# A change to a kernel

A Trainium2 kernel in raw Bass. Each change is traced through the code before it is run; then its result is given, and at the end why.

## The inputs

From the reference program:

~~~python
D_MODEL = 1024
BATCH = 1
SEQ = 1024
DEPTH = 1
DEC_BATCH = 1
DEC_SEQ = 64
PAST_LEN = 512
CHUNK = 64
D_MIX = D_MODEL
POOL_WINDOWS = (2, 4, 8, 16)
POOL_GROUPS = len(POOL_WINDOWS)
POOL_WIDTH = D_MIX // 2
POOL_GROUP_DIM = POOL_WIDTH // POOL_GROUPS
POOL_HIST = max(POOL_WINDOWS) - 1
SB_WIDTH = D_MIX - POOL_WIDTH
SB_HEAD_DIM = 64
SB_HEADS = SB_WIDTH // SB_HEAD_DIM
QBLOCK = 128
N_GROUPS = 4
EXPERTS_PER_GROUP = 4
N_EXPERTS = N_GROUPS * EXPERTS_PER_GROUP
TOP_K = 2
D_EXPERT = D_MODEL // 4
ALPHA = (2 * DEPTH) ** 0.25
BETA = (8 * DEPTH) ** -0.25
LN_EPS = 1e-5
kernel_name = "hybrid_pool_stickbreak_hmoe_stream_step"
_drawn_inputs = setup_inputs
def setup_inputs(seed: int = 0) -> dict:
    key = jax.random.key(seed)
    ks = jax.random.split(key, 24)
    def nrm(k, shape, scale=1.0):
        return jax.random.normal(k, shape, jnp.float32) * scale
    d = D_MODEL
    col_scale = jnp.concatenate([
        jnp.full((POOL_WIDTH,), BETA, jnp.float32),
        jnp.ones((2 * SB_WIDTH,), jnp.float32),
        jnp.full((SB_WIDTH,), BETA, jnp.float32)])
    return {
        'x_prompt': nrm(ks[0], (BATCH, SEQ, d)),
        'x_sample': nrm(ks[1], (DEC_BATCH, DEC_SEQ, d)),
        'c_prompt': nrm(ks[2], (BATCH, d)),
        'c_sample': nrm(ks[3], (DEC_BATCH, d)),
        'cache_k': nrm(ks[4], (DEPTH, DEC_BATCH, PAST_LEN, SB_HEADS, SB_HEAD_DIM)),
        'cache_v': nrm(ks[5], (DEPTH, DEC_BATCH, PAST_LEN, SB_HEADS, SB_HEAD_DIM), BETA),
        'state_pool': nrm(ks[6], (DEPTH, DEC_BATCH, POOL_HIST, POOL_WIDTH), BETA),
        'w_mod': nrm(ks[7], (DEPTH, d, 6 * d), 0.1 * d ** -0.5),
        'b_mod': nrm(ks[8], (DEPTH, 6 * d), 0.02),
        'w_in': nrm(ks[9], (DEPTH, d, POOL_WIDTH + 3 * SB_WIDTH), d ** -0.5) * col_scale,
        'w_pool': nrm(ks[10], (DEPTH, POOL_GROUPS, POOL_GROUP_DIM, POOL_GROUP_DIM), POOL_GROUP_DIM ** -0.5),
        'pool_scale': 1.0 + nrm(ks[11], (DEPTH, POOL_WIDTH), 0.1),
        'w_out': nrm(ks[12], (DEPTH, D_MIX, d), BETA * D_MIX ** -0.5),
        'ln1_g': 1.0 + nrm(ks[13], (DEPTH, d), 0.05),
        'ln1_b': nrm(ks[14], (DEPTH, d), 0.02),
        'ln2_g': 1.0 + nrm(ks[15], (DEPTH, d), 0.05),
        'ln2_b': nrm(ks[16], (DEPTH, d), 0.02),
        'w_group': nrm(ks[17], (DEPTH, d, N_GROUPS), d ** -0.5),
        'b_group': nrm(ks[18], (DEPTH, N_GROUPS), 0.01),
        'w_router': nrm(ks[19], (DEPTH, d, N_EXPERTS), d ** -0.5),
        'b_router': nrm(ks[20], (DEPTH, N_EXPERTS), 0.01),
        'w_up': nrm(ks[21], (DEPTH, N_EXPERTS, d, 2 * D_EXPERT), d ** -0.5),
        'w_down': nrm(ks[22], (DEPTH, N_EXPERTS, D_EXPERT, d), BETA * D_EXPERT ** -0.5),
    }
def setup_inputs(seed=0):
    import zlib
    import numpy as np
    out = dict(_drawn_inputs(seed))
    spreads = {}
    factors = {'cache_k': 5.884,
     'cache_v': 2.904,
     'state_pool': 3.453,
     'ln2_b': 2.859,
     'b_group': 6.268,
     'b_router': 26.479}
    for name, (base, spread) in spreads.items():
        noise = np.random.default_rng([zlib.crc32(name.encode()), seed]).standard_normal(out[name].shape)
        drawn = base * np.exp(spread * noise) if base else spread * noise
        out[name] = __import__('jax').numpy.asarray(drawn.astype(out[name].dtype))
    for name, factor in factors.items():
        out[name] = (out[name] * factor).astype(out[name].dtype)
    return out
~~~

## The kernel

This version passes the check below. Parts that the changes do not touch are left out, as marked.

~~~python
from contextlib import ExitStack, contextmanager
import concourse.bass as bass
from concourse import mybir
ALU = mybir.AluOpType
ACT = mybir.ActivationFunctionType
AX_X = mybir.AxisListType.X
F32 = mybir.dt.float32
F32R = mybir.dt.float32r
BF16 = mybir.dt.bfloat16
I32 = mybir.dt.int32
P = 128
D = 1024
KC = D // P
SEQ, DEC = 1024, 64
NT = SEQ + DEC
PT = SEQ // P
TILES = PT + 1
# ... lines 18 to 27 left out
HIST = 15
EPS = 1e-5
ALPHA = 2.0 ** 0.25
FC = 16
CH = [(0, 364), (364, 364), (728, 362)]
HALF = 728
GROUPS = [(0, 2), (2, 4), (4, 6), (6, 9)]
NG, EPG, NE = 4, 4, 16
DE = 256
SLOT_TILES = (2 * NT - NE) // P + NE
SLOT_TILES_MIN = -(-2 * NT // P)
# ... lines 39 to 45 stand in the diff
def one_room(nc, ctx, shape, *tensors):
# ... lines 47 to 55 left out
def rooms(nc, ctx, *tensors):
    out = []
    for n, (name, shape, dt) in enumerate(tensors):
        guard = nc.sbuf_tensor(name, shape, dt)
        if n < len(tensors) - 1:
            out.append(guard.__enter__())
            guard.__exit__(None, None, None)
        else:
            out.append(ctx.enter_context(guard))
    return out
class Tally:
    def __init__(self, sem):
        self.sem, self.n, self.turns = sem, 0, 0
# ... lines 69 to 77 left out
    before = {t: t.n for t in per}
# ... lines 79 to 86 left out
def build(nc, x_prompt, x_sample, c_prompt, c_sample, cache_k, cache_v, state_pool,
# ... lines 88 to 90 left out
    def dram(name, shape, dt=F32):
        return nc.dram_tensor(name, shape, dt, kind="Internal").ap()
# ... lines 93 to 99 stand in the diff
        ident = osb("ident", [P, P])
# ... lines 101 to 106 stand in the diff
                 osb("tri", [P, P], BF16), osb("ones", [P, P], BF16), osb("tokrow", [P, 1]), osb("tokcol", [P, TILES], BF16),
                 osb("spare_row", [P, 1])]
        with ExitStack() as mid:
            proj = mid.enter_context(nc.sbuf_tensor("proj", [P, FC, NT], F32))
            utail = mid.enter_context(nc.sbuf_tensor("utail", [P, 4, 2, HIST], F32))
# ... lines 112 to 116 left out
            vprev = mid.enter_context(nc.sbuf_tensor("vprev", [P, 4], F32))
# ... lines 118 to 127 stand in the diff
            w_pool, pool_scale, w_group, w_router, b_group, b_router, cache_v):
    with ExitStack() as ctx:
        def sb(name, shape, dt=F32):
            return ctx.enter_context(nc.sbuf_tensor(name, shape, dt))
        def sem(name):
            return ctx.enter_context(nc.semaphore(name))
# ... lines 134 to 142 left out
        bias = sb("bias", [P, 2, 2])
# ... lines 144 to 176 left out
        IDENT, MODB, CONSTS = 2, 4, 7
# ... lines 178 to 265 left out
            def then(ins):
                step.inc(ins)
                pool.wait_ge(pool_step, step.n)
# ... lines 269 to 456 left out
            def then(ins):
                step.inc(ins)
                dve.wait_ge(a_dve, step.now)
# ... lines 460 to 582 left out
ORDER = (PT,) + tuple(range(PT))
# ... lines 584 to 613 left out
POOL_BESIDE = {
    0: "w1:0 w2:0 w1:1 w2:1 w1:2 w2:2 w1:3 w2:3 w1:4 w2:4 w1:5 w2:5 w1:6 w2:6 w1:7 w2:7 w1:8 w2:8",
# ... lines 616 to 622 stand in the diff
    nu = len(units)
    with ExitStack() as ctx:
        def sb(name, shape, dt=F32):
            return ctx.enter_context(nc.sbuf_tensor(name, shape, dt))
        def sem(name):
            return ctx.enter_context(nc.semaphore(name))
# ... lines 629 to 639 left out
        zeros = sb("zeros", [P, P])
        vlast = sb("vlast", [P, 4, TILES])
# ... lines 642 to 648 stand in the diff
        hi_flat = hi_room[:, :, :].rearrange("p a b -> p (a b)")
# ... lines 650 to 672 left out
        tail_turned, tail_copied, dv_ready, old_ready, dv_turned, dv_copied = map(
            sem, ("tail_turned", "tail_copied", "dv_ready", "old_ready", "dv_turned", "dv_copied"))
# ... lines 675 to 681 stand in the diff
        mix_done, mix_copied, xb_loaded, b_dve = map(sem, ("mix_done", "mix_copied", "xb_loaded", "b_dve"))
        summed, squared, var_ready, rstd_ready = [
            [sem(f"{what}_{of}") for of in ("x1", "hn2")] for what in ("summed", "squared", "var_ready", "b_rstd_ready")]
        res_ready, x1_ready, hn2_ready, x1_stored, hn2_stored = map(
            sem, ("res_ready", "x1_ready", "hn2_ready", "x1_stored", "hn2_stored"))
        h_turned, h_copied, logits_done, logits_copied = map(sem, ("h_turned", "h_copied", "logits_done", "logits_copied"))
        POOL_PIECES = ((0, 512), (512, 512), (SEQ, DEC))
# ... lines 689 to 695 stand in the diff
        tail_bank = {step: n % 8 for n, step in enumerate(tail_steps)}
        def bank(step, n):
# ... lines 698 to 755 left out
        def _(pool):
            pool.memset(mask[:, :], 0.0).then_inc(b_const, 1)
            pool.wait_ge(b_const, 1)
            pool.affine_select(out=mask[:, 512 - P:512], in_=mask[:, 512 - P:512], compare_op=ALU.is_gt, fill=1.0, base=0,
                               pattern=[[-1, P]], channel_multiplier=1).then_inc(b_const, 1)
# ... lines 761 to 770 stand in the diff
            count_up(prio[:, :], [[-1, EPG]], EPG, 0)
            count_up(tiota[:, :], [[1, TC]], 0, 0)
# ... lines 773 to 777 left out
            pool.memset(ones[:, :], 1.0).then_inc(b_const, 1)
            pool.wait_ge(b_const, CONSTS + 1)
            pool.affine_select(out=tri[:, :], in_=ones[:, :], compare_op=ALU.is_gt, fill=0.0, base=0,
                               pattern=[[1, P]], channel_multiplier=-1)
            def power(of, n):
                r = rows(ORDER[n])
                pool.wait_ge(var_ready[of], n + 1)
# ... lines 785 to 791 stand in the diff
                for g in range(4):
                    mm = pe.transpose(psum[0:HIST, 4 + b, g * P:(g + 1) * P], utail[:, g, b, :], ident[:, :])
# ... lines 794 to 1041 left out
        def _(dve):
            step_ = Tally(b_dve)
            gained = {}
            def then(ins):
                step_.inc(ins)
                dve.wait_ge(b_dve, step_.n)
# ... lines 1048 to 1110 left out
            def centre(of, n):
                r = rows(ORDER[n])
                dve.tensor_scalar(mean[of][0:r, n:n + 1], sums[of][0:r, n:n + 1], -1.0 / D, None, ALU.mult)
                dve.tensor_scalar(mean32[of][0:r, n:n + 1], sums[of][0:r, n:n + 1], -1.0 / (32 * D), None, ALU.mult).then_inc(summed[of], 1)
# ... lines 1115 to 1158 left out
                dve.tensor_tensor(logits[0:r, ORDER[n], :], bank("R", n)[0:r, 0:NLOG], blog[0:r, :], ALU.add).then_inc(logits_copied, 1)
            for u in range(nu + LAG + 1):
# ... lines 1161 to 1170 left out
                for step, n in beside(DVE_BESIDE, u):
# ... lines 1172 to 1188 left out
                    elif step in ("B1", "B2"):
# ... lines 1190 to 1196 stand in the diff
            return ctx.enter_context(nc.sbuf_tensor(name, shape, dt))
        def sem(name):
            return ctx.enter_context(nc.semaphore(name))
        NW = 3
# ... lines 1201 to 1203 left out
        UP, DN = KC * 2 * DE, 2 * D
        WE = UP + DN
# ... lines 1206 to 1212 stand in the diff
        sg = sb("sg", [P, DE])
# ... lines 1214 to 1216 left out
        minus = sb("minus", [P, P], F32R)
# ... lines 1218 to 1231 left out
        gates = sb("gates", [P, TILES, 2])
# ... lines 1233 to 1239 stand in the diff
        sv = sb("sv", [P, TILES, NE])
        slotf = sb("slotf", [P, TILES, 2])
        slots = sb("slots", [P, TILES, 2], I32)
        posi = sb("posi", [P, TILES, 2], I32)
        sti = sb("sti", [P, TILES, 2], I32)
# ... lines 1245 to 1258 stand in the diff
        tab = sb("tab", [P, TC], I32)
# ... lines 1260 to 1266 left out
        ids = sb("ids", [P, TC], I32)
        idst = sb("idst", [P, 2], I32)
        idsy = sb("idsy", [P, 2], I32)
        spare = sb("spare", [P, P])
        sums = sb("sums", [P, TILES])
        mean = sb("mean", [P, TILES])
# ... lines 1273 to 1277 left out
        assert (NE - 2) % NW == 2 and (NE - 1) % NW == 0
# ... lines 1279 to 1293 stand in the diff
        down_loaded = [sem(f"down_loaded{s}") for s in range(NW)]
        first_hi, up_ready, down_ready = map(sem, ("first_hi", "up_ready", "down_ready"))
        gathered = [sem("gathered0"), sem("gathered1")]
        idst_ready = sem("idst_ready")
        minus_ready, x_turned, xh_copied, x_lowed, x_ready = map(sem, ("minus_ready", "x_turned", "xh_copied", "x_lowed", "x_ready"))
# ... lines 1299 to 1310 stand in the diff
        def wide(ap, n):
# ... lines 1312 to 1314 left out
        def _(sp):
            def tiles_to(e):
                return sp.value_load(cumi[0:1, e:e + 1], min_val=1, max_val=SLOT_TILES + 1)
            def load(e):
                s, at = e % NW, e % NW * WE
# ... lines 1320 to 1334 left out
                sp.dma_start(we_raw[:, at + UP:at + WE].rearrange("p (k n) -> p k n", k=2), dn).then_inc(down_loaded[s], 16)
# ... lines 1336 to 1341 left out
                load(e)
# ... lines 1343 to 1371 stand in the diff
                    sp.wait_ge(finished, j + 1)
                else:
                    sp.wait_ge(normed, TILES)
                sp.dma_start(dst, x1[j][0:rows(j)]).then_inc(out_stored2, 16)
            sp.wait_ge(out_stored2, 16 * TILES)
        @block.vector
        def _(dve):
            step = Tally(r_dve)
            def then(ins):
                step.inc(ins)
                dve.wait_ge(r_dve, step.n)
# ... lines 1383 to 1452 left out
            def split(e, n):
# ... lines 1454 to 1463 left out
                dve.tensor_tensor(we_lo[:, a:b], raw, we_hi[:, a:b].bitcast(F32), ALU.subtract).then_inc(ready, 1)
# ... lines 1465 to 1469 left out
            for n in range(3):
# ... lines 1471 to 1483 stand in the diff
            split(0, 0)
# ... lines 1485 to 1523 stand in the diff
            dve.wait_ge(normed, TILES - 1)
            dve.scalar_tensor_tensor(out=last[0:r], in0=last[0:r], scalar=rs[0:r, TILES - 1:TILES], in1=l2b[0:r],
                                     op0=ALU.mult, op1=ALU.add).then_inc(normed, 1)
        @block.gpsimd
# ... lines 1528 to 1541 stand in the diff
                    pool.wait_ge(x_turned, turned)
                pool.indirect_dma_start(xg[:, t % 2, :], None, hn2_d, bass.IndirectOffsetOnAxis(ids[:, t:t + 1], 0)).then_inc(gathered[t % 2], 16)
            def fetch(s, named):
# ... lines 1545 to 1554 stand in the diff
                if turned is not None:
                    pool.wait_ge(act_turned, turned)
                pool.wait_ge(act_mid, t + 1)
                pool.tensor_tensor(actv[:, :], sg[:, :], au[:, DE:2 * DE], ALU.mult).then_inc(act_ready, 1)
# ... lines 1559 to 1565 left out
            less = pool.value_load(ntile[0:1, 0:1], min_val=SLOT_TILES_MIN // 2 - 1, max_val=SLOT_TILES // 2 - 2)
            with pool.Fori(1, less + 1) as i:
# ... lines 1568 to 1589 stand in the diff
                pool.tensor_scalar(var[0:r, j:j + 1], var[0:r, j:j + 1], 1.0 / D, EPS, ALU.mult, ALU.add).then_inc(d_vare, 1)
                pool.wait_ge(d_vare, j + 1)
                pool.tensor_tensor(rs[0:r, j:j + 1], var[0:r, j:j + 1], mhalf[0:r, 0:1], ALU.pow).then_inc(d_rstd, 1)
            def offset(j):
                r = rows(j)
                pool.wait_ge(normed, j + 1)
                pool.tensor_tensor(x1[j][0:r], x1[j][0:r], l2b[0:r], ALU.add).then_inc(finished, 1)
            power(0)
            for j in range(1, TILES):
                power(j)
# ... lines 1600 to 1606 stand in the diff
                if e == 1:
                    act.wait_ge(r_shift, 2)
                    act.activation(l2[:, :, :], l2[:, :, :], ACT.Exp).then_inc(r_exp, 1)
                for n, (lo, hi, loaded) in enumerate(((0, UP // 2, up_loaded[e][0]), (UP // 2, UP, up_loaded[e][1]), (UP, WE, down_loaded[e]))):
                    if e * 3 + n < BY_ACT:
                        a, b = e * WE + lo, e * WE + hi
                        act.wait_ge(loaded, 16)
                        act.activation(we_hi[:, a:b], we_raw[:, a:b], ACT.Copy).then_inc(first_hi, 1)
# ... lines 1615 to 1634 left out
            def low_act(t):
                act.wait_ge(at_lowed, t + 1)
                src = psum[:, 3, 0:2 * P].rearrange("p (k c) -> p k c", c=P)
                act.activation(at_lo[:, :, :], src, ACT.Copy).then_inc(at_ready, 1)
            def swish(t, free):
                act.wait_ge(up_done, t + 2)
                if free is not None:
# ... lines 1642 to 1654 stand in the diff
            high_first(1)
# ... lines 1656 to 1667 left out
            less = act.value_load(ntile[0:1, 0:1], min_val=SLOT_TILES_MIN // 2 - 1, max_val=SLOT_TILES // 2 - 2)
            with act.Fori(1, less + 1) as i:
                for s in range(2):
# ... lines 1671 to 1673 left out
                    low_x(t + 1, 1 - s)
# ... lines 1675 to 1699 stand in the diff
                act.wait_ge(gained, j + 1)
                act.wait_ge(d_rstd, j + 1)
                act.activation(x1[j][0:r], x1[j][0:r], ACT.Copy, scale=rs[0:r, j:j + 1]).then_inc(normed, 1)
# ... lines 1703 to 1707 left out
        def _(pe):
# ... lines 1709 to 1720 left out
            def by_slot(bank, lo, hi):
                for t in range(TILES):
                    r = rows(t)
                    for c in range(2):
                        mm = pe.matmul(psum[:, bank, 0:(hi - lo) * TC], onp[0:r, t, c, :],
                                       ont[0:r, t, c, lo:hi, :].rearrange("p n t -> p (n t)"),
                                       start=(t == 0 and c == 0), stop=(t == PT and c == 1))
                mm.then_inc(r_counts, 1)
# ... lines 1729 to 1769 left out
            def places(t):
                both = pe.value_load(tab[0:1, bass.ds(t, 1)], min_val=0, max_val=4095)
                return [(v & 15, nc.s_assert_within(pe.snap(((v >> 4) & 3) * WE), 0, (NW - 1) * WE,
                                                    skip_runtime_bounds_check_because=MADE_SO)) for v in (both & 63, both >> 6)]
            def up(t, s, place, copied, between):
# ... lines 1775 to 1779 left out
                for k in range(KC):
                    if isinstance(t, int) and t == 0 and k % (KC // 2) == 0:
                        pe.wait_ge(x_ready, 1 + k // (KC // 2))
                    if k % (KC // 2) == 0:
                        pe.wait_ge(up_ready, e * 2 + (1 + k // (KC // 2)))
                    for x, w in ((x_hi, we_hi), (x_hi, we_lo), (x_lo, we_hi)):
                        mm = pe.matmul(psum[:, 2, :], x[:, s, k, :], w[:, bass.ds(at + k * 2 * DE, 2 * DE)],
                                       start=(k == 0 and x is x_hi and w is we_hi), stop=(k == KC - 1 and x is x_lo))
# ... lines 1788 to 1794 stand in the diff
                if copied is not None:
                    pe.wait_ge(y_copied, copied)
                for k in range(2):
                    for x, w in ((at_hi, we_hi), (at_hi, we_lo), (at_lo, we_hi)):
# ... lines 1799 to 1805 stand in the diff
# ... lines 1806 to 1817 left out
# ... lines 1818 to 1824 stand in the diff
            up(1, 1, second, 1, step1)
            down(0, first, None)
            less = pe.value_load(ntile[0:1, 0:1], min_val=SLOT_TILES_MIN // 2 - 1, max_val=SLOT_TILES // 2 - 2)
# ... lines 1828 to 1840 left out
            with pe.Fori(1, less + 1) as i:
                for s in range(2):
# ... lines 1843 to 1886 stand in the diff
_OUTS = [(1, SEQ, D), (1, DEC, D), (1, 1, SEQ, HEADS, DH), (1, 1, SEQ, HEADS, DH), (1, 1, HIST, 512),
# ... lines 1888 to 1898 left out
    for i, shape in enumerate(_OUTS):
# ... lines 1900 to 1903 left out
~~~

## The check

Each version is built for the chip and then run in the instruction-level simulator with its race detector on. The run must end, and the outputs must be finite and agree with the reference within bounds. A version can fail by a data race, a semaphore race, a deadlock, NaN or inf, wrong values, a read of memory that it has not written, or a refusal by the build. The simulator fills memory that was never written with NaN and refuses most reads of bytes that still belong to an earlier tile. The race detector takes semaphore waits and drains, with what follows from them, as order. Queue order serves between TensorE's matmuls and transposes, except in the row-tile case below; on another engine it does not order a compute instruction's write after an earlier compute instruction's read, whatever the distance. It also counts as data races, when nothing orders them, two engines on one PSUM bank and 32-partition quadrant, reads included; two matmuls from different row tiles of one tiling mode into one bank and quadrant; and two Pool instructions in which different Q7 cores both read or both write the same 16 partitions, the cores being counted from each operand's start partition. A wait on an engine's compute instruction covers its earlier compute instructions. Most reads of SBUF or PSUM bytes last written under another tensor's name are refused, padding included.

## Change 1, to the kernel above

~~~diff
--- before.py
+++ after.py
@@ -39,7 +39,7 @@
 NSLOT = SLOT_TILES * P
 NLOG = NG + NE
 TC = SLOT_TILES + 4
-FF_ROWS = NT + P
+LATE = 2
 MASKED = -1.0e30
 def rows(i):
     return P if i < PT else DEC
@@ -93,7 +93,7 @@
     mod_d = dram("mod_d", [2, NMOD])
     x1_d = dram("x1_d", [NT, D])
     hn2_d = dram("hn2_d", [NT + P, D])
-    ff_d = dram("ff_d", [2 * FF_ROWS, D])
+    ff_d = dram("ff_d", [NT + P, D])
     with ExitStack() as outer:
         def osb(name, shape, dt=F32):
             return outer.enter_context(nc.sbuf_tensor(name, shape, dt))
@@ -101,6 +101,7 @@
         psum = outer.enter_context(nc.psum_tensor("psum", [P, 8, 512], F32))
         logits = osb("logits", [P, TILES, NLOG])
         mhalf = osb("mhalf", [P, 16])
+        mean_x1 = mhalf[:, 1:1 + TILES]
         with nc.sbuf_tensor("exs", [P, 2, HIST + DEC], F32) as exs:
             pass
         fixed = [osb("prio", [P, EPG]), osb("tiota", [P, TC], BF16), osb("tstart", [P, TC]), osb("ciota", [P, P], BF16),
@@ -118,10 +119,10 @@
             block_a(nc, ident, mhalf, psum, proj, utail, exs, mod_d, x_prompt, x_sample, c_prompt,
                     c_sample, w_mod, b_mod, w_in, state_pool, old_room, cache_k, wp, psc, wgr, blog, vprev,
                     w_pool, pool_scale, w_group, w_router, b_group, b_router, cache_v)
-            block_b(nc, ident, mhalf, psum, proj, utail, logits, fixed, mod_d, x1_d, hn2_d, x_prompt,
+            block_b(nc, ident, mhalf, psum, proj, utail, logits, fixed, mean_x1, mod_d, x1_d, hn2_d, ff_d, x_prompt,
                     x_sample, cache_v, old_room, wp, psc, wgr, blog, vprev, w_out, ln1_g, ln1_b,
                     k_prompt, v_prompt, pool_prompt, k_sample, v_sample, pool_sample)
-        block_c(nc, ident, mhalf, psum, logits, fixed, mod_d, x1_d, hn2_d, ff_d, w_up, w_down, ln2_g, ln2_b,
+        block_c(nc, ident, mhalf, psum, logits, fixed, mean_x1, mod_d, x1_d, hn2_d, ff_d, w_up, w_down, ln2_g, ln2_b,
                 y_prompt, y_sample)
 def block_a(nc, ident, mhalf, psum, proj, utail, exs, mod_d, x_prompt, x_sample, c_prompt, c_sample,
             w_mod, b_mod, w_in, state_pool, stage, cache_k, wp, psc, wgr, blog, vprev,
@@ -616,7 +617,7 @@
 }
 def beside(table, u):
     return [(step.split(":")[0], int(step.split(":")[1])) for step in table.get(u, "").split()]
-def block_b(nc, ident, mhalf, psum, proj, utail, logits, fixed, mod_d, x1_d, hn2_d, x_prompt, x_sample,
+def block_b(nc, ident, mhalf, psum, proj, utail, logits, fixed, mean_x1, mod_d, x1_d, hn2_d, ff_d, x_prompt, x_sample,
             cache_v, old_room, wp, psc, wgr, blog, vprev, w_out, ln1_g, ln1_b,
             k_prompt, v_prompt, pool_prompt, k_sample, v_sample, pool_sample):
     units = attention_units()
@@ -642,7 +643,7 @@
         edge = sb("edge", [P, 4, 2])
         sums = [sb("sums_x1", [P, TILES]), sb("sums_hn2", [P, TILES])]
         mean32 = [sb("mean32_x1", [P, TILES]), sb("mean32_hn2", [P, TILES])]
-        mean = [sb("mean_x1", [P, TILES]), sb("mean_hn2", [P, TILES])]
+        mean = [sb("mean_res", [P, TILES]), mean_x1]
         var = [sb("var_x1", [P, TILES]), sb("var_hn2", [P, TILES])]
         rs = [sb("rs_x1", [P, TILES]), sb("rs_hn2", [P, TILES])]
         vT = proj[:, 12:16, :]
@@ -675,7 +676,7 @@
         wo_loaded = [sem("wo_loaded0"), sem("wo_loaded1")]
         wo_hi_ready, wo_split, mix_hi_ready, mix_lo_ready = map(sem, ("wo_hi_ready", "wo_split", "mix_hi_ready", "mix_lo_ready"))
         rows_in, g1_in, sc2_in = map(sem, ("rows_in", "g1_in", "sc2_in"))
-        b_const, spare_zeroed = map(sem, ("b_const", "spare_zeroed"))
+        b_const, rows_zeroed = map(sem, ("b_const", "rows_zeroed"))
         pool_mixed, pool_copied = map(sem, ("pool_mixed", "pool_copied"))
         z_done, stay_ready, left_ready, a_turned, aT_copied, pv_done, att_copied = map(
             sem, ("z_done", "stay_ready", "left_ready", "a_turned", "aT_copied", "pv_done", "att_copied"))
@@ -689,7 +690,7 @@
         gather_made = 1
         sample_units = sum(u[0] == PT for u in units)
         EVEN = 112
-        CACHE_LOADS, EARLY_STORES, CONSTS = 16 * 4, 16 * (TILES + 2), 5
+        CACHE_LOADS, EARLY_STORES, CONSTS = 16 * 4, 16 * (TILES + 2), 6
         ACT_TILES, DVE_TILES = TILES // 2, TILES - TILES // 2
         block = ctx.enter_context(nc.Block())
         tail_steps = beside(PE_BESIDE, nu + LAG)
@@ -761,10 +762,11 @@
             pool.memset(v_sh[0:1, 0, :], 0.0).then_inc(b_const, 1)
             pool.memset(zeros[:, :], 0.0).then_inc(b_const, 1)
             pool.memset(logits[:, PT, :], 0.0).then_inc(b_const, 1)
+            pool.memset(mean_x1[:, :], 0.0).then_inc(b_const, 1)
             pool.wait_ge(rows_in, 16 * 5)
             pool.wait_ge(b_const, CONSTS)
             pool.dma_start(hn2_d[NT:NT + P, :].rearrange("p (k n) -> p k n", n=P),
-                           zeros[:, None, :].broadcast_to([P, KC, P])).then_inc(spare_zeroed, 16)
+                           zeros[:, None, :].broadcast_to([P, KC, P])).then_inc(rows_zeroed, 16)
             prio, tiota, tstart, ciota, tri, ones, tokrow, tokcol, spare_row = fixed
             def count_up(dst, pattern, base, down):
                 pool.iota(dst, pattern, base=base, channel_multiplier=down, allow_small_or_imprecise_dtypes=True)
@@ -785,7 +787,11 @@
                 pool.tensor_tensor(rs[of][0:r, n:n + 1], var[of][0:r, n:n + 1], mhalf[0:r, 0:1], ALU.pow).then_inc(rstd_ready[of], 1)
             for step, n in beside(POOL_BESIDE, 0):
                 power(0 if step == "w1" else 1, n)
-            pool.wait_ge(spare_zeroed, 16)
+                if n == 0 and step == "w2":
+                    for dst in (ff_d[0:SEQ, :].rearrange("(p a) (b n) -> p (a b) n", p=P, n=P),
+                                ff_d[SEQ:NT, :].rearrange("(p a) (b n) -> p (a b) n", p=DEC, n=P)):
+                        pool.dma_start(dst, zeros[0:dst.shape[0], None, :].broadcast_to(list(dst.shape))).then_inc(rows_zeroed, 16)
+            pool.wait_ge(rows_zeroed, 48)
         @block.tensor
         def _(pe):
             for b in range(2):
@@ -1190,7 +1196,7 @@
                         shift_up(int(step[1]) - 1, n)
                     else:
                         copy_logits(n)
-def block_c(nc, ident, mhalf, psum, logits, fixed, mod_d, x1_d, hn2_d, ff_d, w_up, w_down, ln2_g, ln2_b,
+def block_c(nc, ident, mhalf, psum, logits, fixed, mean_x1, mod_d, x1_d, hn2_d, ff_d, w_up, w_down, ln2_g, ln2_b,
             y_prompt, y_sample):
     with ExitStack() as ctx:
         def sb(name, shape, dt=F32):
@@ -1206,7 +1212,9 @@
         we_rows, we_hi = one_room(nc, ctx, [P, NW * WE], ("we_rows", F32), ("we_hi", F32R))
         we_raw, we_lo = one_room(nc, ctx, [P, NW * WE], ("we_raw", F32), ("we_lo", F32R))
         xg = sb("xg", [P, 2, D])
-        x_parts = sb("x_parts", [P, 4, KC, P], F32R)
+        late_y, x_parts = rooms(nc, ctx, ("late_y", [P, 4, D], F32), ("x_parts", [P, 4, KC, P], F32R))
+        late_hi = [x_parts[:, 2 + k].rearrange("p k c -> p (k c)") for k in range(LATE)]
+        late_lo = [x_parts[:, k].rearrange("p k c -> p (k c)") for k in range(LATE)]
         x_hi, x_lo = x_parts[:, 0:2], x_parts[:, 2:4]
         onp, yst = rooms(nc, ctx, ("onp", [P, TILES, 2, P], BF16), ("yst", [P, 2, D], F32))
         au = sb("au", [P, 2 * DE])
@@ -1233,7 +1241,16 @@
         gate_parts = [sb(f"gate_part{n}", [P, TILES, 2], BF16) for n in range(3)]
         both = sb("both", [P, TILES, NE], BF16)
         prio, tiota, tstart, ciota, tri, ones, tokrow, tokcol, spare_row = fixed
-        one_row = sb("one_row", [1, P])
+        late_ids = sb("late_ids", [P, LATE], I32)
+        late_gate = sb("late_gate", [P, LATE])
+        late_idf = sb("late_idf", [P, LATE])
+        late_own = sb("late_own", [P, LATE])
+        late_other = sb("late_other", [P, LATE])
+        late_at = sb("late_at", [P, LATE, TILES])
+        late_sum = sb("late_sum", [P, LATE])
+        late_mean = sb("late_mean", [P, LATE])
+        from_x1 = sb("from_x1", [P, TILES])
+        alpha = sb("alpha", [P, P])
         needi = sb("needi", [P, NE], I32)
         cum = sb("cum", [P, NE])
         base = sb("base", [P, NE])
@@ -1245,14 +1262,8 @@
         posb = sb("posb", [P, TILES, 2], BF16)
         stb = sb("stb", [P, TILES, 2], BF16)
         ahead = sb("ahead", [P, TILES, 2], BF16)
-        odd = sb("odd", [P, TILES, 2], I32)
-        upper = sb("upper", [P, TILES, 2])
-        upshift = sb("upshift", [P, TILES, 2], BF16)
-        shift_row = sb("shift_row", [P, TC])
-        idsf = sb("idsf", [P, TC])
-        out_ids = sb("out_ids", [P, TC], I32)
-        ont = sb("ont", [P, TILES, 2, 7, TC], BF16)
-        onf = ont[:, :, :, 6, :]
+        ont, late_places = rooms(nc, ctx, ("ont", [P, TILES, 2, 6, TC], BF16), ("late_places", [P, LATE, TILES, P], F32R))
+        onf = ont[:, :, :, 5, :]
         cmp = xg[:, 0, 0:TC * NE].rearrange("p (t e) -> p t e", e=NE)
         gslot = sb("gslot", [P, TC])
         texpf = sb("texpf", [P, TC])
@@ -1279,15 +1290,15 @@
         def tiles_in(buf, slot, n):
             return [buf[:, slot * WE + q * D:slot * WE + (q + 1) * D] for q in range(n)]
         x1 = tiles_in(we_raw, 1, 6) + tiles_in(we_rows, 1, 6)[3:]
-        l2g_row = tiles_in(we_rows, 1, 1)[0][0:1, :]
-        ff_low = tiles_in(we_raw, 2, 6) + tiles_in(we_rows, 2, 3)
-        l2b, g2s, g2p = tiles_in(we_rows, 2, 6)[3:]
-        ff_up = tiles_in(we_raw, 0, 6) + tiles_in(we_rows, 0, 3)
+        g2p, g2s, l2g = tiles_in(we_rows, 1, 3)
+        ff = tiles_in(we_raw, 2, 6) + tiles_in(we_rows, 2, 3)
+        l2b = tiles_in(we_rows, 2, 4)[3]
+        late_scale = [xg[:, k, :] for k in range(LATE)]
+        LATE_BANK = (4, 6)
         def pair(bank):
             return psum[:, bank:bank + 2, :].rearrange("p b n -> p (b n)")
-        l2g = pair(0)
-        def both_of(j):
-            return pair((4, 2, 6)[j % 3])
+        def sum_of(j):
+            return pair((0, 4, 2, 6)[j % 4])
         r_const, r_dve, r_exp, r_shift, r_both, r_counts = map(sem, ("r_const", "r_dve", "r_exp", "r_shift", "r_both", "r_counts"))
         oneh_ready, tables_ready, ids_ready = map(sem, ("oneh_ready", "tables_ready", "ids_ready"))
         up_loaded = [[sem(f"up_loaded{s}_{half}") for half in range(2)] for s in range(NW)]
@@ -1299,12 +1310,13 @@
         up_done, au_copied, act_mid, act_ready = map(sem, ("up_done", "au_copied", "act_mid", "act_ready"))
         act_turned, ah_copied, at_lowed, at_ready = map(sem, ("act_turned", "ah_copied", "at_lowed", "at_ready"))
         down_done, y_copied, ff_complete = map(sem, ("down_done", "y_copied", "ff_complete"))
-        scattered = [sem("scattered0"), sem("scattered1")]
+        scattered = sem("scattered")
         FF_GROUPS = ((0, 1), (1, 3), (3, 6), (6, TILES))
         ff_in = [sem(f"ff_in{n}") for n in range(len(FF_GROUPS))]
         ff_group = [n for n, (lo, hi) in enumerate(FF_GROUPS) for _ in range(lo, hi)]
-        x1_in, out_stored2, low_in = map(sem, ("x1_in", "out_stored2", "low_in"))
-        rows3_in, tail_sums = map(sem, ("rows3_in", "tail_sums"))
+        x1_in, l2b_in, out_stored2, tail_sums = map(sem, ("x1_in", "l2b_in", "out_stored2", "tail_sums"))
+        late_named, last_down, late_ready = map(sem, ("late_named", "last_down", "late_ready"))
+        ROWS_IN = 16 * (TILES + 3)
         rows_cleared = sem("rows_cleared")
         d_sum, d_mean, d_var, d_vare, d_rstd, gained, normed, finished = map(
             sem, ("d_sum", "d_mean", "d_var", "d_vare", "d_rstd", "gained", "normed", "finished"))
@@ -1343,29 +1355,18 @@
             sp.wait_ge(down_ready, last_slot + 1)
             sp.wait_ge(down_done, tiles_to(last_slot))
             sp.wait_ge(r_counts, 2)
-            sp.dma_start(l2g_row, ln2_g[0:1, :]).then_inc(x1_in, 16)
             for j in range(TILES):
                 sp.dma_start(x1[j][0:rows(j)], x1_d[j * P:j * P + rows(j), :]).then_inc(x1_in, 16)
+            sp.dma_start(g2p, mod_d[0, 5 * D:6 * D].partition_broadcast(P)).then_inc(x1_in, 16)
+            sp.dma_start(g2s, mod_d[1, 5 * D:6 * D].partition_broadcast(P)).then_inc(x1_in, 16)
+            sp.dma_start(l2g, ln2_g[0].partition_broadcast(P)).then_inc(x1_in, 16)
             sp.wait_ge(down_ready, last_slot + 2)
             sp.wait_ge(down_done, tiles_to(last_slot + 1))
-            sp.dma_start(g2p, mod_d[0, 5 * D:6 * D].partition_broadcast(P)).then_inc(rows3_in, 16)
-            sp.dma_start(l2b, ln2_b[0].partition_broadcast(P)).then_inc(rows3_in, 16)
-            sp.dma_start(g2s[0:DEC], mod_d[1, 5 * D:6 * D].partition_broadcast(DEC)).then_inc(rows3_in, 16)
-            def load_ff(half, n):
-                for j in range(*FF_GROUPS[n]):
-                    dst, at = (ff_up if half else ff_low)[j], half * FF_ROWS + j * P
-                    done = low_in if n < 2 and half == 0 else ff_in[n]
-                    sp.dma_start(dst[0:rows(j)], ff_d[at:at + rows(j), :]).then_inc(done, 16)
             sp.wait_ge(ff_complete, 1)
-            load_ff(0, 0)
-            load_ff(0, 1)
-            sp.wait_ge(ff_complete, 2)
-            sp.wait_ge(down_ready, NE)
-            load_ff(1, 0)
-            load_ff(1, 1)
-            for n in (2, 3):
-                load_ff(0, n)
-                load_ff(1, n)
+            for j in range(TILES):
+                if j == 3:
+                    sp.dma_start(l2b, ln2_b[0].partition_broadcast(P)).then_inc(l2b_in, 16)
+                sp.dma_start(ff[j][0:rows(j)], ff_d[j * P:j * P + rows(j), :]).then_inc(ff_in[ff_group[j]], 16)
             for j in range(TILES):
                 dst = y_prompt[0, j * P:(j + 1) * P, :] if j < PT else y_sample[0]
                 if j < TILES - 1:
@@ -1471,13 +1472,6 @@
                 then(dve.tensor_copy(gate_parts[n][:, :, :], gates[:, :, :]))
                 if n < 2:
                     then(dve.tensor_tensor(gates[:, :, :], gates[:, :, :], gate_parts[n][:, :, :], ALU.subtract))
-            then(dve.tensor_scalar(odd[:, :, :], sti[:, :, :], 1, None, ALU.bitwise_and))
-            for c in range(2):
-                last = dve.tensor_tensor(upper[:, :, c], slotf[:, :, c], slotf[:, :, 1 - c], ALU.is_gt)
-            then(last)
-            then(dve.tensor_tensor(upper[:, :, :], upper[:, :, :], odd[:, :, :], ALU.subtract))
-            then(dve.tensor_scalar(upshift[:, :, :], upper[:, :, :], float(FF_ROWS), None, ALU.mult))
-            dve.tensor_tensor(ont[:, :, :, 5, :], onf, upshift[:, :, :, None].broadcast_to(full + [TC]), ALU.mult)
             for n in range(3):
                 last = dve.tensor_tensor(ont[:, :, :, 2 + n, :], onf, gate_parts[n][:, :, :, None].broadcast_to(full + [TC]), ALU.mult)
             last.then_inc(oneh_ready, 1)
@@ -1485,39 +1479,68 @@
             split(0, 1)
             split(0, 2)
             dve.wait_ge(r_counts, 3)
-            dve.wait_ge(r_const, 4)
-            then(dve.tensor_tensor(idsf[:, :], psum[:, 7, 3 * TC:4 * TC], shift_row[:, :], ALU.add))
-            dve.tensor_tensor(out_ids[:, :], idsf[:, :], ids[:, :], ALU.add)
             dve.tensor_reduce(gslot[:, :], psum[:, 7, 0:3 * TC].rearrange("p (n t) -> p t n", n=3), AX_X, ALU.add).then_inc(ids_ready, 1)
             for e in range(1, NE):
                 for n in range(3):
                     split(e, n)
+            def scale_late():
+                dve.wait_ge(late_named, 2 * LATE)
+                dve.tensor_scalar(from_x1[:, :], mean_x1[:, :], ALPHA, None, ALU.mult)
+                then(dve.tensor_copy(late_idf[:, :], late_ids[:, :]))
+                then(dve.tensor_scalar(late_idf[:, :], late_idf[:, :], -float(NT), None, ALU.add))
+                then(dve.tensor_scalar(late_other[:, :], late_idf[:, :], -float(DEC), None, ALU.is_ge))
+                then(dve.tensor_tensor(late_other[:, :], late_other[:, :], late_gate[:, :], ALU.mult))
+                then(dve.tensor_tensor(late_own[:, :], late_gate[:, :], late_other[:, :], ALU.subtract))
+                for k in range(LATE):
+                    last = dve.tensor_scalar(late_at[:, k, :], tokcol[:, :], -1.0, late_idf[:, k:k + 1], ALU.mult, ALU.add)
+                then(last)
+                for k in range(LATE):
+                    dve.tensor_tensor(late_places[:, k], ciota[:, None, :].broadcast_to([P, TILES, P]),
+                                      late_at[:, k, :, None].broadcast_to([P, TILES, P]), ALU.is_equal)
+                dve.wait_ge(x1_in, ROWS_IN)
+                for k in range(LATE):
+                    last = dve.tensor_scalar(late_scale[k], g2s, late_other[:, k:k + 1], None, ALU.mult)
+                then(last)
+                for k in range(LATE):
+                    last = dve.scalar_tensor_tensor(out=late_scale[k], in0=g2p, scalar=late_own[:, k:k + 1], in1=late_scale[k],
+                                                    op0=ALU.mult, op1=ALU.add)
+                then(last)
+            def keep_late(k):
+                y = late_y[:, k, :]
+                dve.wait_ge(last_down, k + 1)
+                then(dve.scalar_tensor_tensor(out=y, in0=pair(LATE_BANK[k]), scalar=1.0, in1=late_scale[k],
+                                              op0=ALU.mult, op1=ALU.mult, accum_out=late_sum[:, k:k + 1]))
+                then(dve.tensor_scalar(late_mean[:, k:k + 1], late_sum[:, k:k + 1], -1.0 / D, None, ALU.mult))
+                dve.tensor_scalar(late_hi[k], y, late_mean[:, k:k + 1], None, ALU.add).then_inc(late_ready, 1)
+                dve.wait_ge(late_ready, 2 * k + 1)
+                dve.scalar_tensor_tensor(out=late_lo[k], in0=y, scalar=late_mean[:, k:k + 1], in1=late_hi[k].bitcast(F32),
+                                         op0=ALU.add, op1=ALU.subtract).then_inc(late_ready, 1)
             def add_up(j):
                 r = rows(j)
-                y = both_of(j)[0:r]
-                dve.wait_ge(tail_sums, j + 2)
-                then(dve.tensor_tensor(y, y, (g2p if j < PT else g2s)[0:r], ALU.mult))
-                dve.scalar_tensor_tensor(out=x1[j][0:r], in0=x1[j][0:r], scalar=ALPHA, in1=y,
-                                         op0=ALU.mult, op1=ALU.add, accum_out=sums[0:r, j:j + 1]).then_inc(d_sum, 1)
-            def centre(j):
-                r = rows(j)
+                lo, hi = FF_GROUPS[ff_group[j]]
+                dve.wait_ge(ff_in[ff_group[j]], 16 * (hi - lo))
+                dve.scalar_tensor_tensor(out=sum_of(j)[0:r], in0=ff[j][0:r], scalar=1.0, in1=(g2p if j < PT else g2s)[0:r],
+                                         op0=ALU.mult, op1=ALU.mult, accum_out=sums[0:r, j:j + 1]).then_inc(d_sum, 1)
                 dve.wait_ge(d_sum, j + 1)
-                dve.tensor_scalar(mean[0:r, j:j + 1], sums[0:r, j:j + 1], -1.0 / D, None, ALU.mult).then_inc(d_mean, 1)
+                dve.scalar_tensor_tensor(out=mean[0:r, j:j + 1], in0=sums[0:r, j:j + 1], scalar=-1.0 / D,
+                                         in1=from_x1[0:r, ORDER.index(j):ORDER.index(j) + 1],
+                                         op0=ALU.mult, op1=ALU.add).then_inc(d_mean, 1)
             def gain(j):
                 r = rows(j)
                 dve.wait_ge(d_mean, j + 1)
                 dve.wait_ge(d_var, j + 1)
-                dve.scalar_tensor_tensor(out=x1[j][0:r], in0=x1[j][0:r], scalar=mean[0:r, j:j + 1], in1=l2g[0:r],
+                dve.scalar_tensor_tensor(out=x1[j][0:r], in0=sum_of(j)[0:r], scalar=mean[0:r, j:j + 1], in1=l2g[0:r],
                                          op0=ALU.add, op1=ALU.mult).then_inc(gained, 1)
-            dve.wait_ge(x1_in, 16 * (1 + TILES))
-            dve.wait_ge(rows3_in, 48)
-            dve.wait_ge(tail_sums, 1)
+            scale_late()
+            keep_late(0)
+            add_up(0)
+            keep_late(1)
+            add_up(1)
+            add_up(2)
             for j in range(TILES):
-                add_up(j)
-                centre(j)
-                if j >= 1:
-                    gain(j - 1)
-            gain(TILES - 1)
+                gain(j)
+                if j + 3 < TILES:
+                    add_up(j + 3)
             last, r = x1[TILES - 1], rows(TILES - 1)
             dve.wait_ge(gained, TILES)
             dve.wait_ge(d_rstd, TILES)
@@ -1528,14 +1551,8 @@
         def _(pool):
             pool.memset(spare[:, :], 0.0).then_inc(r_const, 1)
             pool.wait_ge(r_const, 1)
-            for half in range(2):
-                pool.memset(shift_row[:, half:TC:2], float(FF_ROWS * half)).then_inc(r_const, 1)
-                at = NT + half * FF_ROWS
-                pool.dma_start(ff_d[at:at + P, :].rearrange("p (k n) -> p k n", n=P),
-                               spare[:, None, :].broadcast_to([P, KC, P])).then_inc(scattered[half], 16)
-            pool.memset(one_row[:, :], 1.0).then_inc(r_const, 1)
-            pool.wait_ge(scattered[0], 16)
-            pool.wait_ge(scattered[1], 16)
+            pool.dma_start(ff_d[NT:NT + P, :].rearrange("p (k n) -> p k n", n=P),
+                           spare[:, None, :].broadcast_to([P, KC, P])).then_inc(scattered, 16)
             pool.wait_ge(ids_ready, 1)
             def fetch_first(t, turned):
                 if turned is not None:
@@ -1545,10 +1562,12 @@
                 pool.wait_ge(idst_ready, named)
                 pool.sem_inc(rows_cleared, 1)
                 pool.indirect_dma_start(xg[:, s, :], None, hn2_d, bass.IndirectOffsetOnAxis(idst[:, s:s + 1], 0)).then_inc(gathered[s], 16)
-            def scatter(t, s):
+            def scatter(t, s, done):
+                pool.wait_ge(scattered, done)
                 pool.wait_ge(y_copied, t + 1)
                 pool.sem_inc(rows_cleared, 1)
-                pool.indirect_dma_start(ff_d, bass.IndirectOffsetOnAxis(idsy[:, s:s + 1], 0), yst[:, s, :], None).then_inc(scattered[s], 16)
+                pool.indirect_dma_start(ff_d, bass.IndirectOffsetOnAxis(idsy[:, s:s + 1], 0), yst[:, s, :], None,
+                                        compute_op=ALU.add).then_inc(scattered, 16)
             def gate_act(t, turned):
                 pool.wait_ge(au_copied, t + 1)
                 pool.tensor_tensor(sg[:, :], au[:, 0:DE], sg[:, :], ALU.mult).then_inc(act_mid, 1)
@@ -1568,22 +1587,17 @@
                 for s in range(2):
                     t = i * 2 + s
                     fetch(1 - s, t - 1)
-                    scatter(t - 2, s)
+                    scatter(t - 2, s, i * 32 + 16 * s - 16)
                     gate_act(t, t)
-            scatter(less * 2, 0)
+            scatter(less * 2, 0, less * 32 + 16)
             gate_act(less * 2 + 2, less * 2 + 2)
-            scatter(less * 2 + 1, 1)
+            scatter(less * 2 + 1, 1, less * 32 + 32)
             gate_act(less * 2 + 3, less * 2 + 3)
-            scatter(less * 2 + 2, 0)
-            pool.wait_ge(scattered[0], less * 16 + 48)
-            pool.wait_ge(scattered[1], less * 16 + 32)
-            pool.sem_inc(ff_complete, 1)
-            scatter(less * 2 + 3, 1)
             pool.wait_ge(gathered[0], less * 16 + 48)
             pool.wait_ge(gathered[1], less * 16 + 32)
-            pool.wait_ge(scattered[1], less * 16 + 48)
+            pool.wait_ge(scattered, less * 32 + 48)
             pool.sem_inc(ff_complete, 1)
-            pool.wait_ge(rows3_in, 48)
+            pool.wait_ge(l2b_in, 16)
             def power(j):
                 r = rows(j)
                 pool.wait_ge(d_var, j + 1)
@@ -1600,7 +1614,8 @@
                 offset(j - 1)
         @block.scalar
         def _(act):
-            act.activation(minus[:, :], ident[:, :], ACT.Copy, scale=-1.0).then_inc(minus_ready, 1)
+            act.activation(minus[:, :], ident[:, :], ACT.Copy, scale=-1.0)
+            act.activation(alpha[:, :], ident[:, :], ACT.Copy, scale=ALPHA).then_inc(minus_ready, 1)
             act.wait_ge(r_shift, 1)
             act.activation(gex[:, :, :], gsh[:, :, :], ACT.Exp).then_inc(r_exp, 1)
             for e in range(FIRST):
@@ -1642,13 +1657,13 @@
                     act.wait_ge(act_ready, free)
                 act.activation(sg[:, :], psum[:, 2, 0:DE], ACT.Sigmoid)
                 act.activation(au[:, :], psum[:, 2, :], ACT.Copy).then_inc(au_copied, 1)
-            def copy_y(t, s, free, banks=4):
+            def copy_y(t, s, free):
                 at = slice(t, t + 1) if isinstance(t, int) else bass.ds(t, 1)
                 if free is not None:
-                    act.wait_ge(scattered[s], free)
-                act.activation(idsy[:, s:s + 1], out_ids[:, at], ACT.Copy)
+                    act.wait_ge(scattered, free)
+                act.activation(idsy[:, s:s + 1], ids[:, at], ACT.Copy)
                 act.wait_ge(down_done, t + 2)
-                act.activation(yst[:, s, :], pair(banks), ACT.Copy, scale=gslot[:, at]).then_inc(y_copied, 1)
+                act.activation(yst[:, s, :], pair(4), ACT.Copy, scale=gslot[:, at]).then_inc(y_copied, 1)
             def name_rows(t, s):
                 act.activation(idst[:, s:s + 1], ids[:, bass.ds(t, 1)], ACT.Copy).then_inc(idst_ready, 1)
             high_first(0)
@@ -1675,25 +1690,27 @@
                     high_act(t - 1)
                     low_act(t - 1)
                     swish(t, t)
-                    copy_y(t - 1, 1 - s, i * 16 + 16 * s)
+                    copy_y(t - 1, 1 - s, i * 32 + 16 * s - 16)
             t = less * 2 + 2
             high_x(t + 1, 1)
             low_x(t + 1, 1)
+            for k in range(LATE):
+                act.activation(late_ids[:, k:k + 1], ids[:, bass.ds(t + k, 1)], ACT.Copy).then_inc(late_named, 1)
+                act.activation(late_gate[:, k:k + 1], gslot[:, bass.ds(t + k, 1)], ACT.Copy).then_inc(late_named, 1)
             high_act(t - 1)
             low_act(t - 1)
             swish(t, t)
-            copy_y(t - 1, 1, less * 16 + 16)
+            copy_y(t - 1, 1, less * 32 + 16)
             high_act(t)
             low_act(t)
             swish(t + 1, t + 1)
             high_act(t + 1)
             low_act(t + 1)
-            copy_y(t, 0, less * 16 + 32)
-            copy_y(t + 1, 1, less * 16 + 32, 6)
             def spread(j):
                 r = rows(j)
                 act.wait_ge(d_mean, j + 1)
-                act.activation(ff_low[j][0:r], x1[j][0:r], ACT.Square, bias=mean[0:r, j:j + 1],
+                act.wait_ge(tail_sums, j + 1)
+                act.activation(ff[j][0:r], sum_of(j)[0:r], ACT.Square, bias=mean[0:r, j:j + 1],
                                accum_out=var[0:r, j:j + 1]).then_inc(d_var, 1)
             def normalise(j):
                 r = rows(j)
@@ -1788,7 +1805,7 @@
                     if k == KC - 1:
                         mm.then_inc(up_done, 1)
                     between(k)
-            def down(t, place, copied, banks=4):
+            def down(t, place, copied, banks=4, done=down_done):
                 e, at = place
                 pe.wait_ge(at_ready, t + 1)
                 pe.wait_ge(down_ready, e + 1)
@@ -1799,7 +1816,7 @@
                         for half in range(2):
                             mm = pe.matmul(psum[:, banks + half, :], x[:, k, :], w[:, bass.ds(at + (UP + k * D + half * 512), 512)],
                                            start=(k == 0 and x is at_hi and w is we_hi), stop=(k == 1 and x is at_lo))
-                mm.then_inc(down_done, 1)
+                mm.then_inc(done, 1)
             def step0(k):
                 if k == 4:
                     turn_x(1, 1, 16, 2)
@@ -1818,7 +1835,7 @@
             lower_first(0)
             lower_first(1)
             pe.wait_ge(oneh_ready, 2)
-            by_slot(7, 2, 6)
+            by_slot(7, 2, 5)
             first, second = places(1)
             up(0, 0, first, None, step0)
             turn_x(2, 0, 32, 3)
@@ -1843,44 +1860,33 @@
                     tile(i * 2 + s, s, i * 16 + 16 * (s + 1))
             tile(less * 2 + 2, 0, less * 16 + 32)
             tile(less * 2 + 3, 1, None)
-            def half_row(row, banks, half):
-                return pe.matmul(banks[:, half * 512:half * 512 + 512], one_row[:, :], row[:, half * 512:half * 512 + 512],
-                                 start=True, stop=True)
-            def keep_busy(bank, n):
+            def keep_busy(n, columns):
                 for _ in range(n):
-                    pe.matmul(psum[:, bank, 0:P], ident[:, :], ident[:, :], start=True, stop=True)
+                    mm = pe.matmul(psum[:, 2, 0:columns], ident[:, :], ident[:, None, :].broadcast_to([P, columns // P, P]),
+                                   start=True, stop=True)
+                return mm
             turn_act(less * 2 + 3, less * 2 + 3)
-            pe.wait_ge(x_ready, less * 2 + 5)
-            keep_busy(0, 2)
+            keep_busy(2, P).then_inc(last_down, 1)
             lower_act(less * 2 + 3)
-            keep_busy(0, 4)
-            down(less * 2 + 3, places(less * 2 + 4)[0], None, 6)
-            pe.wait_ge(x1_in, 16 * (1 + TILES))
-            pe.wait_ge(x_ready, less * 2 + 5)
-            keep_busy(0, 10)
-            half_row(l2g_row, l2g, 0)
-            half_row(l2g_row, l2g, 1).then_inc(tail_sums, 1)
-            def put(j, ff):
+            keep_busy(1, 512)
+            down(less * 2 + 3, places(less * 2 + 4)[0], None, LATE_BANK[1], last_down)
+            pe.wait_ge(late_ready, 1)
+            pe.matmul(psum[:, 3, :], minus[:, :], late_hi[0][:, 0:512], start=True, stop=True)
+            pe.wait_ge(x1_in, ROWS_IN)
+            for j in range(TILES):
                 r = rows(j)
+                pe.wait_ge(d_sum, j + 1)
                 for half in range(2):
-                    mm = pe.matmul(both_of(j)[0:r, half * 512:half * 512 + 512], ident[0:r, 0:r], ff[j][0:r, half * 512:half * 512 + 512],
-                                   start=(ff is ff_low), stop=(ff is ff_up))
-                return mm
-            pe.wait_ge(low_in, 48)
-            pe.wait_ge(y_copied, less * 2 + 3)
-            put(0, ff_low)
-            pe.wait_ge(au_copied, less * 2 + 4)
-            pe.wait_ge(at_ready, less * 2 + 4)
-            put(1, ff_low)
-            pe.wait_ge(y_copied, less * 2 + 4)
-            put(2, ff_low)
-            for j in range(TILES):
-                group, (lo, hi) = ff_group[j], FF_GROUPS[ff_group[j]]
-                pe.wait_ge(ff_in[group], 16 * (hi - lo) * (1 if group < 2 else 2))
-                if j >= 3:
-                    pe.wait_ge(d_sum, j - 2)
-                    put(j, ff_low)
-                put(j, ff_up).then_inc(tail_sums, 1)
+                    cols = slice(half * 512, half * 512 + 512)
+                    pe.matmul(sum_of(j)[0:r, cols], alpha[0:r, 0:r], x1[j][0:r, cols], start=False, stop=False, skip_group_check=True)
+                for k in range(LATE):
+                    for n, part in enumerate((late_hi[k], late_lo[k])):
+                        pe.wait_ge(late_ready, 2 * k + n + 1)
+                        for half in range(2):
+                            cols = slice(half * 512, half * 512 + 512)
+                            mm = pe.matmul(sum_of(j)[0:r, cols], late_places[:, k, j, 0:r], part[:, cols], start=False,
+                                           stop=(k == LATE - 1 and n == 1), skip_group_check=True)
+                mm.then_inc(tail_sums, 1)
 _INS = ["x_prompt", "x_sample", "c_prompt", "c_sample", "cache_k", "cache_v", "state_pool",
         "w_mod", "b_mod", "w_in", "w_pool", "pool_scale", "w_out", "ln1_g", "ln1_b", "ln2_g", "ln2_b",
         "w_group", "b_group", "w_router", "b_router", "w_up", "w_down"]
~~~

### Trace

1. The hunks in order.
   - `FF_ROWS` goes, `LATE = 2` comes. `ff_d` becomes [NT + P, D].
   - `mean_x1` is a view of `mhalf[:, 1:10]`, passed to blocks b and c.
   - Block b: the hn2 means live in `mean_x1`, `CONSTS` is 6, `rows_zeroed` replaces `spare_zeroed`, and two DMAs zero `ff_d[0:NT]`.
   - Block c buffers: `late_y` shares a room with `x_parts`, `late_places` with `ont` (now 6 planes), plus `late_*` columns, `from_x1` and `alpha`. `late_scale` lies in `xg`, and `sum_of` uses bank pairs 0, 4, 2, 6.
   - SP: row loads move to `x1_in`, `l2b` gets `l2b_in`, one ff half remains.
   - DVE: upshift lines go; `scale_late`, `keep_late` and a new `add_up` come.
   - Pool: scatters accumulate on one semaphore `scattered`; the last two scatters go.
   - ACT: `alpha`, late ids and gates, no copy of the last two tiles.
   - PE: `last_down`, `keep_busy` into bank 2, a lone matmul into bank 3, tail sums onto DVE-written PSUM.

2. Constants. Before the wait, `b_const` receives mask 1, select 2, v_sh 3, zeros 4, logits 5, mean_x1 6, which agrees with `CONSTS` 6. DVE writes of hn2 means come after `rstd_ready` of the first norm. Pool raises that after its memset, so the two writes are ordered. `mhalf[0:r, 0:1]` stays outside columns 1 to 9.

3. Zeroing of `ff_d`. For SEQ, p=128, a=8, b=8, and (a b)=64 merges because 8*128=1024. For DEC, p=64 and a=1. `rows_zeroed` gets 16+16+16=48, as awaited. `w2:0` occurs once in the table. Block c then zeroes rows NT up, and the first scatter waits `scattered` 16 (i=1, s=0: 32-16). Each further scatter waits for the previous one, so accumulates never overlap. The last awaited value is less*32+48: 16 plus 2*less+2 scatters of 16. It matches.

4. Planes. `onf` is plane 5, gates are 2 to 4, and `by_slot(7, 2, 5)` covers 3*TC columns, which `gslot` reads. This agrees. What `ahead` and `tokcol` hold is left out; with tokcol = 128t - NT the formula for `late_at` gives ids - 128t. A spare id NT+p gives p+64 for tile 8, outside the 64 columns used there.

5. Removed increments. Does SP still reach its `down_done` waits? `copy_y` waits `t + 2`, so one increment precedes tile 0. Tiles 0 to 2*less+2 then give 2*less+4. Expert 15's tiles are not needed by `tiles_to(last_slot + 1)`, so with at least one such tile the value suffices. `last_down` reaches 1 from the second `keep_busy` matmul, behind tile 2*less+2's down in TensorE order, and 2 from the last down.

6. `late_y` and `late_lo`. `late_y[:, k]` and `x_parts[:, k]` are the same bytes. `late_lo[k]` is written elementwise over `y` at the same addresses, after `late_ready` 2k+1, so the preceding reader has finished. Reads of `y` follow a write under `late_y`. `late_hi[k]` is `x_parts[:, 2+k]`, whose last readers, the up matmuls, precede `last_down` 1.

7. Written bits for `start=False` onto DVE data. The Trainium skill's PSUM page states that VectorE writes leave the bits alone and a matmul without `first_mm` adds where they are set. Banks 4 to 7 have full 512-column down outputs. Bank 2 gets `keep_busy(1, 512)`. Bank 3 gets `pe.matmul(psum[:, 3, :], minus[:, :], late_hi[0][:, 0:512], start=True, stop=True)`. Banks 0 and 1 rest on left-out `turn_x` lines.

8. When does that bank 3 matmul run relative to DVE's write of bank 3? PE order at the end: `down(..., LATE_BANK[1], last_down)`, then `pe.wait_ge(late_ready, 1)`, then the matmul into bank 3 with no `then_inc`, then `x1_in`, then `d_sum` 1. DVE order: `scale_late()`, `keep_late(0)`, `add_up(0)`, `keep_late(1)`, `add_up(1)`, `add_up(2)`. `sum_of(2)` is pair 2, banks 2 and 3.

9. Waits between `keep_late(0)` and the write in `add_up(2)`:
   - `late_ready` 1 and 3 are DVE's own.
   - `last_down` 2 is raised by the last down, which precedes the bank 3 matmul on PE.
   - `ff_in[0]`, `ff_in[1]` come from SP, which waits `ff_complete` from Pool. Right before it Pool waits on gathers and scatters; its earlier waits, such as `act_turned`, reach no PE work as late as that matmul.
   - `d_sum` 1 and 2 are DVE's own.

   The first PE increment after that matmul is `tail_sums` 1. Only ACT's `spread` waits for it, and DVE sees it first through `d_var` in `gain(0)`, which follows `add_up(2)`. So nothing orders PE's write of bank 3 with DVE's write `out=sum_of(j)[0:r]` at j=2. The same bytes are involved, columns 512 to 1023 of the pair. If the matmul came late it would even replace the product.

10. Does timing or `late_ready` close it? PE needs `late_ready` 1 only to start; nothing reports its completion to DVE. Bank 2 differs: its `keep_busy` matmuls precede `last_down` 2, which DVE awaits. Bank 3 therefore stays open.

11. `late_scale[0]` in `xg[:, 0]`. Pool's final waits name less*16+48 for `gathered[0]` and less*16+32 for `gathered[1]`: less+3 gathers in slot 0. The run has 2*less+4 tiles, thus less+2 per slot. One surplus gather, tile 2*less+4, fills slot 0 and is issued in the last loop trip. DVE overwrites `xg[:, 0]` after `late_named` 4 and `x1_in` only. `late_named` follows `low_x` of tile 2*less+3, whose gather is on the other semaphore. The DMA page says the full semaphore count is the ordering available, and no printed wait before `scale_late` gives it for this gather. This is a second likely race; part of the fetch code is left out.

12. Remaining places. Banks 4 and 5 for j=1: `keep_late(0)` read them and waited on itself, and no later PE matmul writes them before `d_sum` 2. Banks 6 and 7 for j=3: `gain(0)` comes first and `keep_late(1)` has read them. Each new DVE operation has at most one PSUM tensor input. In `spread`, ACT waits `tail_sums` before reading; DVE's `gain` waits `d_var`. The `late_places` room was last read by `by_slot`, and `late_named` comes long after that.

13. Ranking. The bank 3 pair (step 9) is unordered on every schedule and visible in printed lines; the surplus gather (step 11) points to the same class. Nothing found stops the build or hangs earlier. The forecast is a data race report, on `xg` or PSUM bank 3, in block c's tail.

Verdict before the run: it fails with a data race (chance of passing: 8 in 100).

### Result

The version failed with a data race.

~~~text
RaceCondition: Single-core race (core 0)
WRITE(xg) without proper synchronization with prior op WRITE(xg) that updates gathered0 to 208, but this WRITE only waited on gathered0 >= 192. The prior op is SDMA packets on SWDGE queue 0 (qPoolDynamic) engines 0,1,2,3,4,5,6,7,8,9,10,11,12,13,14,15 (#48 on engine 0).
Prior Instruction I-6543 :  PL DMACopy out=[dt.float32@xg_set:[[2048, 128], [1, 1024]]] in=[dt.float32@hn2_d_set:[[1024, 1216], [1, 1024]], dt.int32@idst_set:[[2, 128], [1, 1]], R[Pool_last_index_6541]] queue=qPoolDynamic mode=Copy oob_is_err=True cce_op=AluOpType.bypass single_packet=False ant_dge_precooked=False  update:S[gathered0]+=16
Current Instruction I-6377 : DVE TensorScalarPtr wait:S[x1_in]>=192 out=[dt.float32@xg_set:[[2048, 128], [1, 1024]]] in=[dt.float32@we_rows_set+7168:[[18432, 128], [1, 1024]], dt.float32@late_other_set:[[2, 128], [1, 1]]] op0=AluOpType.mult reverse0=False op1=AluOpType.bypass reverse1=False apply_transpose=False is_tensor_scalar_addr=False is_scalar_tensor_tensor=False is_tensor_tensor_scan=False negate_second_output=False 
~~~

## Trying a fix

Step 11 found this fault: I-6543 is the surplus slot 0 gather that takes `gathered0` to 208, with `less` 10 by less*16+48. The `late_scale` write I-6377 inherits only 192. ACT can supply the full count before `late_named`. Step 9's open bank 3 pair needs its own increment and wait.

~~~diff
--- before.py
+++ after.py
@@ -1537,4 +1537,5 @@
             keep_late(1)
             add_up(1)
+            dve.wait_ge(last_down, LATE + 1)
             add_up(2)
             for j in range(TILES):
@@ -1695,4 +1696,5 @@
             high_x(t + 1, 1)
             low_x(t + 1, 1)
+            act.wait_ge(gathered[0], less * 16 + 48)
             for k in range(LATE):
                 act.activation(late_ids[:, k:k + 1], ids[:, bass.ds(t + k, 1)], ACT.Copy).then_inc(late_named, 1)
@@ -1872,5 +1874,5 @@
             down(less * 2 + 3, places(less * 2 + 4)[0], None, LATE_BANK[1], last_down)
             pe.wait_ge(late_ready, 1)
-            pe.matmul(psum[:, 3, :], minus[:, :], late_hi[0][:, 0:512], start=True, stop=True)
+            pe.matmul(psum[:, 3, :], minus[:, :], late_hi[0][:, 0:512], start=True, stop=True).then_inc(last_down, 1)
             pe.wait_ge(x1_in, ROWS_IN)
             for j in range(TILES):
~~~

ACT now waits for the surplus gather before the instructions whose `late_named` DVE awaits, and DVE awaits the bank 3 matmul before its product. Pool issues that gather without needing any later ACT work, and `late_ready` 1 comes before the new DVE wait, so neither wait should deadlock. `last_down` reaches 3 in PE order after 1 and 2. The remaining risk is a hidden fault in the tail, such as written bits or wrong values resting on left-out lines. Chance of passing: 77 in 100.

The patched version passed the check.

The pass shows that the two added orders let the version through; neither order was tested alone, and the patched version was not run on a chip. The patch cures both pairs and keeps the whole change. ACT's `high_act(t - 1)` and what follows now also stand behind the surplus gather, an overlap given up. That Pool needs no later ACT work for it rests partly on left-out lines.

## Why change 1 failed

The deciding rule, from the message and the Trainium skill's page on DMA, is that a DMA's own semaphore shows that its data has landed only once it has reached that DMA's full completion count. Before the change no printed tail line wrote `xg`, so the surplus rows landed unused, and Pool's closing waits covered them. A chip is exposed too: a late gather would replace the scale with the zeroed spare rows of `hn2_d` (not run).

For bank 3 the rule is that PE's queue orders PE alone: DVE is ordered behind a matmul by a wait, or a chain of waits, that needs an increment carried by that matmul or by a later PE compute instruction, or by a later PE drain or what follows from that drain. Before the change DVE wrote the tail's PSUM pairs only after `tail_sums`, which PE raised behind its matmuls.

The trace in hindsight. The forecast was right. Step 11 decided it: "One surplus gather, tile 2*less+4, fills slot 0" is the reported pair. Part of the fetch code was left out there.

Step 13 left open which race is reported; the message names `xg`. The bank 3 race of steps 8 to 10 stands in the printed code: no increment on PE's lone matmul reached DVE before `add_up(2)`. No message shows it. The patched version does not have it: that matmul now raises `last_down` to 3, awaited just before `add_up(2)`.

Step 4 guessed `tokcol`, and step 7 left banks 0 and 1 to unprinted lines; the pass makes both doubts unlikely.

To carry over. When a change reuses a prefetch buffer as scratch after a software-pipelined loop, count the gathers issued per slot against those consumed, and check that the new writer, on whichever engine, is ordered behind the completion of the surplus one.
